# A change to a kernel

A Trainium2 kernel in raw Bass. Each change is traced through the code before it is run; then its result is given, and at the end why.

## The inputs

From the reference program:

~~~python
D_MODEL = 2048
BATCH = 1
SEQ = 512
DEPTH = 1
DEC_BATCH = 8
DEC_SEQ = 8
PAST_LEN = 512
PAGE_SIZE = 128
HEAD_DIM = 128
ATTN_HEADS = 8
DIL_GROUPS = ((128, 1), (512, 4), (2048, 16))
N_DIL = len(DIL_GROUPS)
ATTN_WIDTH = ATTN_HEADS * HEAD_DIM
QKV_WIDTH = N_DIL * ATTN_WIDTH
CHUNK = 128
GMLP_GROUPS = 8
GMLP_GROUP_DIM = 128
GMLP_WIDTH = GMLP_GROUPS * GMLP_GROUP_DIM
ROPE_THETA = 10000.0
LN_EPS = 1e-5
DN_ALPHA = float(2 * DEPTH) ** 0.25
DN_BETA = float(8 * DEPTH) ** -0.25
SPLIT_SIZES = (QKV_WIDTH, QKV_WIDTH, QKV_WIDTH, ATTN_WIDTH, GMLP_WIDTH, GMLP_WIDTH, GMLP_WIDTH, D_MODEL, D_MODEL)
SPLIT_POINTS = tuple(int(s) for s in np.cumsum(SPLIT_SIZES)[:-1])
IN_WIDTH = int(sum(SPLIT_SIZES))
kernel_name = "gated_dilated_attn_gmlp_deepnorm_step"
_drawn_inputs = setup_inputs
def setup_inputs(seed: int = 0) -> dict:
    key = jax.random.key(seed)
    ks = jax.random.split(key, 24)
    f32 = jnp.float32
    def nrm(k, shape, scale):
        return jax.random.normal(k, shape, f32) * scale
    inp = {}
    inp['x_prompt'] = nrm(ks[0], (BATCH, SEQ, D_MODEL), 1.0)
    inp['x_sample'] = nrm(ks[1], (DEC_BATCH, DEC_SEQ, D_MODEL), 1.0)
    for g, (win, _) in enumerate(DIL_GROUPS):
        keep = min(win, PAST_LEN)
        shp = (DEPTH, DEC_BATCH, keep, ATTN_HEADS, HEAD_DIM)
        inp['cache_k_w%d' % win] = nrm(ks[2 + 2 * g], shp, 1.0)
        inp['cache_v_w%d' % win] = nrm(ks[3 + 2 * g], shp, 1.0)
    inp['w_in'] = nrm(ks[8], (DEPTH, D_MODEL, IN_WIDTH), D_MODEL ** -0.5)
    inp['b_in'] = nrm(ks[9], (DEPTH, IN_WIDTH), 0.01)
    inp['w_s'] = nrm(ks[10], (DEPTH, GMLP_GROUPS, CHUNK, CHUNK), CHUNK ** -0.5)
    inp['b_s'] = 1.0 + nrm(ks[11], (DEPTH, GMLP_GROUPS, CHUNK), 0.1)
    inp['ln_v_g'] = 1.0 + nrm(ks[12], (DEPTH, GMLP_WIDTH), 0.05)
    inp['ln_v_b'] = nrm(ks[13], (DEPTH, GMLP_WIDTH), 0.02)
    inp['w_o_a'] = nrm(ks[14], (DEPTH, GMLP_WIDTH, D_MODEL), DN_BETA * GMLP_WIDTH ** -0.5)
    inp['w_o_b'] = nrm(ks[15], (DEPTH, ATTN_WIDTH, D_MODEL), DN_BETA * ATTN_WIDTH ** -0.5)
    inp['w_out'] = nrm(ks[16], (DEPTH, D_MODEL, D_MODEL), DN_BETA * D_MODEL ** -0.5)
    inp['ln_g'] = 1.0 + nrm(ks[17], (DEPTH, D_MODEL), 0.05)
    inp['ln_b'] = nrm(ks[18], (DEPTH, D_MODEL), 0.02)
    return inp
def setup_inputs(seed=0):
    import zlib
    import numpy as np
    out = dict(_drawn_inputs(seed))
    spreads = {}
    factors = {'cache_k_w128': 8.0,
     'cache_v_w128': 8.0,
     'cache_k_w512': 8.0,
     'cache_v_w512': 8.0,
     'cache_k_w2048': 8.0,
     'cache_v_w2048': 8.0,
     'b_in': 4.732,
     'b_s': 8.0,
     'ln_v_b': 2.754,
     'w_o_b': 3.869,
     'ln_b': 2.846}
    for name, (base, spread) in spreads.items():
        noise = np.random.default_rng([zlib.crc32(name.encode()), seed]).standard_normal(out[name].shape)
        drawn = base * np.exp(spread * noise) if base else spread * noise
        out[name] = __import__('jax').numpy.asarray(drawn.astype(out[name].dtype))
    for name, factor in factors.items():
        out[name] = (out[name] * factor).astype(out[name].dtype)
    return out
~~~

## The kernel

This version passes the check below. Parts that the changes do not touch are left out, as marked.

~~~python
from contextlib import ExitStack
import numpy as np
import concourse.bass as bass
from concourse import mybir
F32 = mybir.dt.float32
F32R = mybir.dt.float32r
ALU = mybir.AluOpType
ACT = mybir.ActivationFunctionType
P = 128
D = 2048
SEQ = 512
DEC_B = 8
DEC_T = 8
SAMP = DEC_B * DEC_T
TOK = SEQ + SAMP
HALF = TOK // 2
HEADS = 8
GROUPS = 3
KB = D // P
QB = 4
WIDTH = HEADS * P
IN_WIDTH = 136 * P
COL_K, COL_V = GROUPS * WIDTH, 2 * GROUPS * WIDTH
COL_ZB = 3 * GROUPS * WIDTH
COL_U, COL_VA, COL_ZA = COL_ZB + WIDTH, COL_ZB + 2 * WIDTH, COL_ZB + 3 * WIDTH
COL_GA = COL_ZB + 4 * WIDTH
COL_GB = COL_GA + D
PAST = 512
LN_EPS = 1e-5
ALPHA = float(2.0) ** 0.25
SCALE = float(P) ** -0.5
MASKED = -3.0e38
CACHED = 7 * P
NEW = GROUPS * SAMP
CHUNKS = 10
SLOTS = 4 * CHUNKS
LEAD = 3
Q_GATE = 9 * SLOTS
Q_A = Q_GATE + 7 * 8
Q_B = Q_A + 16 * 6
Q_OUT = Q_B + 16 * 6
Q_END = Q_OUT + 16 * 4
R_GATE = 9 * CHUNKS
R_A = R_GATE + 14
R_B = R_A + 16
R_OUT = R_B + 16
def slot_qk(i):
    return 18 + 3 * i
def slot_turn_p(i):
    return 20 + 3 * i
def slot_pv(i):
    return 22 + 3 * i
SLOT_PVS = [32, 33, 34, 35, 36, 36, 37, 37]
def turn_names(attends, kind):
    out = []
    for s in range(SLOTS):
        if attends:
            if s % 2 == 0 and s < 16:
                out += [(s, ("kt", s // 2, 0)), (s, ("kt", s // 2, 1))]
            for i in range(4):
                if s == slot_turn_p(i):
                    out += [(s, ("pt", i, 0)), (s, ("pt", i, 1))]
            if s == 30:
                out += [(s, ("pts", 0)), (s, ("pts", 1))]
        if kind == "head":
            for g in range(GROUPS):
                if s == 12 * g + 11:
                    out += [(s, ("k", g, 0)), (s, ("k", g, 1))]
                if s == 12 * g + 13:
                    out += [(s, ("v", g, 0)), (s, ("v", g, 1))]
        else:
            for j in range(8):
                if s == 4 * j + 5:
                    out += [(s, ("va", j, 0)), (s, ("va", j, 1))]
    return out
TURNS_FIRST = turn_names(False, "head")
TURNS_HEAD = turn_names(True, "head")
TURNS_GMLP = turn_names(True, "gmlp")
def turns_of(f):
    if isinstance(f, int) and f == 0:
        return TURNS_FIRST, 0
    before = len(TURNS_FIRST) + len(TURNS_HEAD) * (f - 1)
    return (TURNS_GMLP if isinstance(f, int) and f == 8 else TURNS_HEAD), before
TURNS_ALL = len(TURNS_FIRST) + 7 * len(TURNS_HEAD) + len(TURNS_GMLP)
SCORES = (["cache", "new", ("qk", 0), ("qk", 1), ("pv", 0), ("qk", 2), ("pv", 1), ("qk", 3),
           ("pv", 2), ("pv", 3), "cached_pv", "sample_out"])
N_SC = len(SCORES)
S_ATT = HEADS * N_SC
SIGNALLED = [n for n in SCORES if n not in ("cache", "cached_pv")]
N_SIG = len(SIGNALLED)
S_SIG = HEADS * N_SIG
CHAIN_FIRST, CHAIN_HEAD = 18, 34
GATE_TABLES = 16 * (5 + 4 + DEC_B)
def build(nc, x_prompt, x_sample, ck, cv, w_in, b_in, w_s, b_s, ln_v_g, ln_v_b, w_o_a, w_o_b,
# ... lines 95 to 97 left out
    yb_d = nc.dram_tensor("yb_scratch", (HEADS, P, TOK), F32, kind="Internal").ap()
    with ExitStack() as ctx:
        sem = lambda name: ctx.enter_context(nc.semaphore(name))
        place = [16512]
        top = 229344
        def sb(name, shape, dt=F32, at=None):
            size = 4 * int(np.prod(shape[1:]))
            if at is None:
                at = place[0]
                place[0] += -(-size // 32) * 32
            assert at + size <= top, (name, at + size)
            return nc.alloc_sbuf_tensor_at(name, list(shape), dt, offset=at)
# ... lines 110 to 125 left out
        pt = sb("pt", [P, 6 * P])
        ss = sb("ss", [SAMP, CACHED + NEW])
        pts = sb("pts", [P, 10, SAMP])
# ... lines 129 to 168 left out
        GQ = GROUPS * TOK
# ... lines 170 to 173 left out
        acc = ctx.enter_context(nc.psum_tensor("acc", [P, 2, 1024], F32))
        turn = ctx.enter_context(nc.psum_tensor("turn", [P, 2, 512], F32))
        scp = ctx.enter_context(nc.psum_tensor("scp", [P, 1024], F32))
# ... lines 177 to 183 left out
        x_loaded, first_in, consts = sem("x_loaded"), sem("first_in"), sem("consts")
# ... lines 185 to 187 left out
        turned, turn_read = sem("turned"), sem("turn_read")
        scored, score_read = sem("scored"), sem("score_read")
        keys_used = sem("keys_used")
# ... lines 191 to 203 left out
        out_turned, out_read = sem("out_turned"), sem("out_read")
# ... lines 205 to 209 left out
        def frame_cols(f, j):
            if isinstance(f, int) and f == 8:
                return COL_VA + j * P if j < 8 else (COL_U if j == 8 else COL_ZA)
            if j == 9:
                return COL_ZB + f * P
            return (0, COL_K, COL_V)[j % 3] + (j // 3) * WIDTH + f * P
        def frames(eng, frame):
            frame(0, 0)
            with eng.Fori(0, 3) as i:
                frame(2 * i + 1, 1)
                frame(2 * i + 2, 0)
            frame(7, 1)
            frame(8, 0)
        def score_no(f, name):
            return N_SC * (f - 1) + SCORES.index(name) + 1
        def signal_no(f, name):
            return N_SIG * (f - 1) + SIGNALLED.index(name) + 1
        @block.sync
        def _(sp):
            def load(q, u, src):
                if not (isinstance(q, int) and q < 4):
                    sp.wait_ge(w_split, q - 3)
                sp.dma_start(raw[:, u % 4, :, :], src).then_inc(w_loaded[u % 4], 16)
            def block_of(w, k, col):
                return w[0, k * P:(k + QB) * P, ds(col, P)].rearrange("(k p) n -> p k n", p=P)
# ... lines 235 to 237 left out
            def frame(f, par):
                for u in range(SLOTS):
                    load(SLOTS * f + u, u, block_of(w_in, QB * (u % 4), frame_cols(f, u // 4)))
# ... lines 241 to 259 left out
        def _(pool):
            pool.dma_start(ident[:], c_id).then_inc(first_in, 16)
            pool.dma_start(bn0[:], b_in[0, 0:P * P].rearrange("(c n) -> c n", n=P)).then_inc(first_in, 16)
            pool.dma_start(bn1[:], b_in[0, P * P:].rearrange("(c n) -> c n", n=P)).then_inc(first_in, 16)
            for dst, src in ((cos, c_cos), (sin, c_sin), (mask, c_mask), (smask, c_smask)):
                pool.dma_start(dst[:], src).then_inc(consts, 16)
            def frame(f, par):
                turns, t0 = turns_of(f)
                names = [n for _, n in turns]
                gmlp = isinstance(f, int) and f == 8
                def store(kind, g):
                    src = knat if kind == "k" else vN[par][g]
                    dst_p, dst_s = (nk_p, nk_s) if kind == "k" else (nv_p, nv_s)
                    stored = k_stored if kind == "k" else v_stored
                    pool.wait_ge(turn_read, t0 + names.index((kind, g, 1)) + 1)
                    if not (isinstance(f, int) and f == 0 and g == 0):
                        pool.wait_ge(stored, 32 * (GROUPS * f + g))
                    keep = dst_p[g].shape[2] // 4
                    pool.dma_start(dst_p[g][0, 0, :, ds(f, 1), :].rearrange("(i r) o d -> i r (o d)", r=4),
                                   src[P - keep:P, 0:4, :]).then_inc(stored, 16)
                    pool.dma_start(dst_s[g][0, :, :, ds(f, 1), :].rearrange("b t o d -> (b t) (o d)"),
                                   src[0:SAMP, 4, :]).then_inc(stored, 16)
                if not gmlp:
                    for g in range(GROUPS):
                        store("k", g)
                        store("v", g)
                else:
                    pool.wait_ge(k_stored, 32 * GROUPS * HEADS)
                    for j in range(8):
                        pool.wait_ge(acc_read, CHUNKS * f + j + 1)
                        if j > 0:
                            pool.wait_ge(turned, t0 + names.index(("va", j - 1, 0)) + 1)
                        pool.tensor_copy(knat[:, 0:4, :].rearrange("p c (r i) -> p c r i", r=4),
                                         stage[:, j % 2, 0:SEQ].rearrange("p (r c i) -> p c r i", r=4, c=4)
                                         ).then_inc(v_sorted, 1)
                if not (isinstance(f, int) and f == 0):
                    a = f - 1
                    pool.wait_ge(y_done, a + 1)
                    pool.dma_start(yb_d[ds(a, 1)].rearrange("o p c -> p (o c)"), yt[:]).then_inc(y_stored, 16)
# ... lines 299 to 311 left out
            pool.wait_ge(g_zero, 1)
            for b in range(DEC_B):
                pool.dma_start(w8n[8 * b:8 * b + 8, :, 8 * b:8 * b + 8],
                               w_s[0, :, 0:8, 0:8].rearrange("g i j -> i g j")).then_inc(g_loaded, 16)
# ... lines 316 to 329 left out
            def residual(n, s):
                pool.dma_start(xn[:, s, 0:4, :], x_res[:, :, ds(n * P, P)]).then_inc(xn_in[s], 16)
                pool.dma_start(xn[0:SAMP, s, 4, :], xs_res[:, ds(n * P, P)]).then_inc(xn_in[s], 16)
            residual(0, 0)
            residual(1, 1)
            with pool.Fori(0, 7) as i:
                for s in range(2):
                    pool.wait_ge(out_read, 4 * i + 2 * s + 2)
                    residual(2 * i + s + 2, s)
            for c in range(5):
                rows = P if c < 4 else SAMP
                dst = (y_prompt[0].rearrange("(i r) d -> r i d", r=4)[c] if c < 4
                       else y_sample.rearrange("b t d -> (b t) d"))
                pool.wait_ge(o_norm, c + 1)
                pool.dma_start(dst, res[0:rows, c, :]).then_inc(o_stored, 16)
        @block.tensor
        def _(pe):
            def quarter(q, u, ks, mh, ml, p, first, last):
                pe.wait_ge(w_split, q + 1)
                for n, k in enumerate(ks):
                    for t, (w, x) in enumerate(((wh, mh), (wh, ml), (wl, mh))):
                        for h in range(2):
                            done = pe.matmul(accv[p][:, h, :], w[:, u % 4, n, :], x[:, k, h * HALF:(h + 1) * HALF],
                                             start=(first and n == 0 and t == 0),
                                             stop=(last and n == QB - 1 and t == 2))
                done.then_inc(w_used, 1)
            def turn_blocks(t0, names, name, pairs):
                n = names.index(name)
                if not (isinstance(t0, int) and t0 + n < 2):
                    pe.wait_ge(turn_read, t0 + n - 1)
                if pairs[0][2:] != (P, P):
                    pe.wait_ge(first_in, 16 * 3)
                bank = n % 2
                for cols, src, rows, width in pairs:
                    done = pe.transpose(turn[0:width, bank, cols:cols + rows], src, ident[0:rows, 0:rows])
                done.then_inc(turned, 1)
            pe.wait_ge(first_in, 16 * 3)
            pe.transpose(turn[:, 0, 0:P], bn0[:], ident[:])
            pe.transpose(turn[:, 0, P:P + 8], bn1[:], ident[0:8, 0:8]).then_inc(b_turned, 1)
            pe.wait_ge(x_loaded, 16 * 5)
            for k in range(KB):
                if k >= 2:
                    pe.wait_ge(x_split, k - 1)
                for r in range(4):
                    pe.transpose(acc[:, k % 2, r * P:(r + 1) * P], xn0[:, r, k * P:(k + 1) * P], ident[:])
                pe.transpose(acc[:, k % 2, SEQ:TOK], xn0[0:SAMP, 4, k * P:(k + 1) * P],
                             ident[0:SAMP, 0:SAMP]).then_inc(x_turned, 1)
            pe.wait_ge(x_split, KB)
            pe.wait_ge(b_ready, 1)
            def frame(f, par):
                turns, t0 = turns_of(f)
                names = [n for _, n in turns]
                attends = not (isinstance(f, int) and f == 0)
                gmlp = isinstance(f, int) and f == 8
                old = 1 - par
                def bank_free(name):
                    if not (isinstance(f, int) and f == 1 and name == "cache"):
                        pe.wait_ge(score_read, score_no(f, name) - 1)
                def keys_turned(b):
                    pe.wait_ge(cache_in[b % 2], 96 * (6 * (f - 1) + b // 2 + 1))
                    for part, tiles in enumerate(((0, 1, 2), (3, 4, 5, 6))):
                        turn_blocks(t0, names, ("kt", b, part),
                                    [(n * P, cache[:, b % 2, t, :], P, P) for n, t in enumerate(tiles)])
                def cache_scores(b):
                    if b == 0:
                        bank_free("cache")
                        pe.wait_ge(q_spread, GROUPS * f)
                    pe.wait_ge(turn_read, t0 + names.index(("kt", b, 1)) + 1)
                    for g, c0, c1, at in ((0, 0, P, 0), (2, P, 3 * P, P), (1, 3 * P, CACHED, 4 * P)):
                        done = pe.matmul(scp[0:SAMP, at:at + c1 - c0], qz[:, g, SAMP * b:SAMP * b + SAMP],
                                         kt[:, c0:c1], start=(b == 0 and g != 2), stop=(b == DEC_B - 1),
                                         skip_group_check=True)
                    done.then_inc(keys_used, 1)
                def new_scores():
                    bank_free("new")
                    for g in range(GROUPS):
                        done = pe.matmul(scp[0:SAMP, g * SAMP:(g + 1) * SAMP], qT[old][g][:, SEQ:TOK],
                                         kT[old][g][:, SEQ:TOK], start=True, stop=True)
                    done.then_inc(scored, 1)
                def prompt_scores(i):
                    bank_free(("qk", i))
                    cols = slice(i * P, (i + 1) * P)
                    pe.matmul(scp[:, 0:SEQ], qT[old][0][:, cols], kT[old][0][:, 0:SEQ], start=True, stop=True)
                    for g in (1, 2):
                        done = pe.matmul(scp[:, SEQ + (g - 1) * P:SEQ + g * P], qT[old][g][:, cols],
                                         kT[old][g][:, cols], start=True, stop=True)
                    done.then_inc(scored, 1)
                def prompt_out(i):
                    bank_free(("pv", i))
                    pe.wait_ge(turn_read, t0 + names.index(("pt", i, 1)) + 1)
                    for n in range(6):
                        g, tile = (0, n) if n < 4 else (n - 3, i)
                        done = pe.matmul(scp[:, 0:P], vN[old][g][:, tile, :], pt[:, n * P:(n + 1) * P],
                                         start=(n == 0), stop=(n == 5))
                    done.then_inc(scored, 1)
                def cached_out(b):
                    if b == 0:
                        bank_free("cached_pv")
                        pe.wait_ge(turn_read, t0 + names.index(("pts", 1)) + 1)
                    slot = b % 4
                    use = 6 * (f - 1) + (4 if b < 4 else 5) + 1 if slot < 2 else 2 * (f - 1) + b // 4 + 1
                    pe.wait_ge(cache_in[slot], 96 * use)
                    for n in range(7):
                        done = pe.matmul(scp[0:DEC_T, b * P:(b + 1) * P], pts[:, n, DEC_T * b:DEC_T * (b + 1)],
                                         cache[:, slot, n, :], start=(n == 0), stop=(n == 6))
                    done.then_inc(pv_used, 1)
                def sample_out():
                    bank_free("sample_out")
                    for g in range(GROUPS):
                        pe.matmul(scp[:, SEQ:SEQ + SAMP], vN[old][g][0:SAMP, 4, :], pts[0:SAMP, 7 + g, :],
                                  start=(g == 0), stop=(g == GROUPS - 1))
                    for b in range(DEC_B):
                        done = pe.transpose(scp[:, DEC_T * b:DEC_T * (b + 1)], osm[:, b * P:(b + 1) * P],
                                            ident[0:DEC_T, 0:DEC_T])
                    done.then_inc(scored, 1)
                for s in range(SLOTS):
                    q = SLOTS * f + s
                    j = s // 4
                    if s % 4 == 0:
                        if not (isinstance(f, int) and f == 0 and j < 2):
                            pe.wait_ge(acc_read, CHUNKS * f + j - 1)
                    quarter(q, s, range(QB * (s % 4), QB * (s % 4) + QB), xh, xl, j % 2, s % 4 == 0, s % 4 == 3)
                    if attends:
                        if s % 2 == 0 and 2 <= s <= 16:
                            cache_scores(s // 2 - 1)
                        if s % 2 == 0 and s < 16:
                            keys_turned(s // 2)
                        if s == 17:
                            new_scores()
                        for i in range(4):
                            if s == slot_qk(i):
                                prompt_scores(i)
                            if s == slot_turn_p(i):
                                pe.wait_ge(normed, 5 * (f - 1) + i + 2)
                                for part in range(2):
                                    turn_blocks(t0, names, ("pt", i, part),
                                                [((n - 4 * part) * P, sc[:, n * P:(n + 1) * P], P, P)
                                                 for n in (range(4) if part == 0 else range(4, 6))])
                            if s == slot_pv(i):
                                prompt_out(i)
                        if s == 30:
                            turn_blocks(t0, names, ("pts", 0),
                                        [(n * SAMP, ss[:, n * P:(n + 1) * P], SAMP, P) for n in range(7)])
                            turn_blocks(t0, names, ("pts", 1),
                                        [(g * SAMP, ss[:, CACHED + g * SAMP:CACHED + (g + 1) * SAMP], SAMP, SAMP)
                                         for g in range(GROUPS)])
                        for b in range(DEC_B):
                            if s == SLOT_PVS[b]:
                                cached_out(b)
                        if s == 38:
                            sample_out()
                    if not gmlp:
                        for g in range(GROUPS):
                            if s == 12 * g + 11:
                                pe.wait_ge(roped, 2 * GROUPS * f + 2 * g + 2)
                                turn_blocks(t0, names, ("k", g, 0),
                                            [(c * P, kT[par][g][:, c * P:(c + 1) * P], P, P) for c in range(4)])
                                turn_blocks(t0, names, ("k", g, 1), [(0, kT[par][g][:, SEQ:TOK], P, SAMP)])
                            if s == 12 * g + 13:
                                pe.wait_ge(acc_read, CHUNKS * f + 3 * g + 3)
                                src = stage[:, (3 * g + 2) % 2, :]
                                turn_blocks(t0, names, ("v", g, 0),
                                            [(c * P, src[:, c * P:(c + 1) * P], P, P) for c in range(4)])
                                turn_blocks(t0, names, ("v", g, 1), [(0, src[:, SEQ:TOK], P, SAMP)])
                    else:
                        for n in range(8):
                            if s == 4 * n + 5:
                                pe.wait_ge(acc_read, CHUNKS * f + n + 1)
                                pe.wait_ge(v_sorted, n + 1)
                                src = stage[:, n % 2, :]
                                turn_blocks(t0, names, ("va", n, 0), [(c * P, knat[:, c, :], P, P) for c in range(4)])
                                turn_blocks(t0, names, ("va", n, 1), [(0, src[:, SEQ:TOK], P, SAMP)])
            frames(pe, frame)
            def mix(g):
                pe.wait_ge(score_read, S_ATT + 3 + g)
                for c in range(4):
                    pe.matmul(scp[:, c * P:(c + 1) * P], vn[:, c, g * P:(g + 1) * P], wct[:, g, :],
                              start=True, stop=True)
                pe.matmul(scp[:, SEQ:SEQ + SAMP], vn[0:SAMP, 4, g * P:(g + 1) * P], w8[:, g, :],
                          start=True, stop=True).then_inc(scored, 1)
            def gate_pair(i, g):
                for s in range(8):
# ... lines 512 to 518 left out
                    if g is None and s >= 6:
                        pe.wait_ge(score_read, S_ATT + s - 6)
                        for n in range(4):
                            done = pe.transpose(scp[:, n * P:(n + 1) * P], wss[:, 4 * (s - 6) + n, :], ident[:])
                        done.then_inc(scored, 1)
                    if i == 1 and s == 0:
                        pe.wait_ge(score_read, S_ATT + 2)
                        for n in range(8):
                            done = pe.transpose(scp[0:SAMP, n * SAMP:(n + 1) * SAMP], w8n[:, n, :],
                                                ident[0:SAMP, 0:SAMP])
                        done.then_inc(scored, 1)
                    if g is not None and s == 6:
                        pe.wait_ge(v_norm, 5)
# ... lines 532 to 542 left out
                            pe.wait_ge(acc_read, R_A)
                            pe.wait_ge(y_split, 8)
                        else:
                            pe.wait_ge(merged, n_merged + 2 * i + half)
                        if first_b and half == 0:
                            pe.wait_ge(yb_split, 8)
                    if v < 4:
                        quarter(q, s, range(QB * v, QB * v + QB), xh, xl, 0, v == 0, v == 3)
                    else:
                        quarter(q, s, range(QB * (v - 4), QB * (v - 4) + QB), yh, yl, 1, v == 4, v == 5)
                    if first_a and s < 2:
                        mix(6 + s)
            branch_pair(0, Q_A, R_A, 0, True, False)
            with pe.Fori(1, 8) as i:
                branch_pair(i, Q_A, R_A, 0, False, False)
            branch_pair(0, Q_B, R_B, 16, False, True)
            with pe.Fori(1, 8) as i:
                branch_pair(i, Q_B, R_B, 16, False, False)
            def out_turn(n, p):
                pe.wait_ge(acc_read, R_OUT + n + 1)
                for part in range(2):
                    if not (isinstance(n, int) and n == 0):
                        pe.wait_ge(out_read, 2 * n + part - 1)
                        if part == 1:
                            pe.wait_ge(first_in, 16 * 3)
                    src = stage[:, p, :]
                    if part == 0:
                        for c in range(4):
                            done = pe.transpose(turn[:, 0, c * P:(c + 1) * P], src[:, c * P:(c + 1) * P], ident[:])
                    else:
                        done = pe.transpose(turn[0:SAMP, 1, 0:P], src[:, SEQ:TOK], ident[:])
                    done.then_inc(out_turned, 1)
            def out_pair(i, first):
                for s in range(8):
                    p = s // 4
                    if s % 4 == 0:
                        if first:
                            pe.wait_ge(acc_read, R_OUT) if p == 0 else pe.wait_ge(merged, 32)
                        else:
                            pe.wait_ge(acc_read, R_OUT + 2 * i + p - 1)
                    if first and p == 0:
                        pe.wait_ge(m_split, QB * (s + 1))
                    quarter(Q_OUT + 8 * i + s, s, range(QB * (s % 4), QB * (s % 4) + QB), xh, xl, p,
                            s % 4 == 0, s % 4 == 3)
                    if s % 4 == 1 and not (first and p == 0):
                        out_turn(2 * i + p - 1, 1 - p)
# ... lines 589 to 593 left out
        def _(act):
            def rounded(c0, u):
                q = 4 * c0 + u
                act.wait_ge(w_loaded[u % 4], 16 * (c0 + u // 4 + 1))
                if not (isinstance(q, int) and q < 4):
                    act.wait_ge(w_used, q - 3)
                nc.scalar.activation(wh[:, u % 4, :, :], raw[:, u % 4, :, :], ACT.Copy).then_inc(w_round, 1)
            def ahead(c0, u):
                rounded(c0, u + LEAD)
            def read_acc(q_end, p, out, func, col):
                act.wait_ge(w_used, q_end)
                nc.scalar.activation(out.rearrange("p (h c) -> p h c", h=2), accv[p], func,
                                     bias=bias[:, ds(col, 1)]).then_inc(acc_read, 1)
# ... lines 607 to 614 left out
            def load_cache(h, src, b, slot):
                dst = cache[:, slot, :, :]
                rows = [c[0, b, :, ds(h, 1), :].rearrange("n o d -> n (o d)") for c in src]
                act.dma_start(dst[:, 0, :], rows[0]).then_inc(cache_in[slot], 16)
                act.dma_start(dst[:, 3:7, :], rows[1].rearrange("(i r) d -> i r d", r=4)).then_inc(cache_in[slot], 16)
                by_class = rows[2].rearrange("(i v u r) d -> v r i u d", v=2, u=2, r=4)
                for r in range(4):
                    act.dma_start(dst[32 * r:32 * r + 32, 1:3, :], by_class[0, r]).then_inc(cache_in[slot], 16)
            def frame(f, par):
# ... lines 624 to 627 left out
                def turn_out(n):
                    name = names[n]
                    bank = n % 2
                    act.wait_ge(turned, t0 + n + 1)
                    if name[0] == "kt":
                        b, part = name[1:]
                        if part == 0 and not (isinstance(f, int) and f == 1 and b == 0):
                            act.wait_ge(keys_used, 8 * (f - 1) + b)
                        out, src = ((kt[:, 0:3 * P], turn[:, bank, 0:3 * P]) if part == 0
                                    else (kt[:, 3 * P:CACHED], turn[:, bank, :]))
                    elif name[0] == "pt":
                        i, part = name[1:]
                        if part == 0 and i > 0:
                            act.wait_ge(scored, signal_no(f, ("pv", i - 1)))
                        out, src = ((pt[:, 0:4 * P], turn[:, bank, :]) if part == 0
                                    else (pt[:, 4 * P:6 * P], turn[:, bank, 0:2 * P]))
# ... lines 644 to 656 left out
                    else:
# ... lines 658 to 661 left out
                        out, src = ((vn[:, 0:4, cols], turn[:, bank, :].rearrange("p (c d) -> p c d", c=4)) if part == 0
                                    else (vn[0:SAMP, 4, cols], turn[0:SAMP, bank, 0:P]))
                    nc.scalar.activation(out, src, ACT.Copy).then_inc(turn_read, 1)
                for s in range(SLOTS):
                    q = SLOTS * f + s
# ... lines 667 to 672 left out
                    if s % 4 == 0 and j >= 0:
                        if not gmlp:
                            if j == 0 and attends:
                                act.wait_ge(turned, t0)
                            if j == 1 and attends:
                                act.wait_ge(roped, 2 * GROUPS * f)
                            if j in (2, 3, 5, 6, 8):
                                act.wait_ge(roped, 2 * GROUPS * f + {2: 1, 3: 2, 5: 3, 6: 4, 8: 5}[j])
                            if j in (4, 7):
                                act.wait_ge(turned, t0 + names.index(("v", j // 3 - 1, 1)) + 1)
                        else:
                            act.wait_ge(turned, t0) if j < 2 else act.wait_ge(turned, t0 + names.index(("va", j - 2, 1)) + 1)
                            if j == 1:
                                act.wait_ge(roped, 2 * GROUPS * HEADS)
# ... lines 687 to 693 left out
                    if attends:
# ... lines 695 to 703 left out
                        if 2 <= (s + 3) // 2 < DEC_B and s % 2 == 1:
                            b = (s + 3) // 2
                            act.wait_ge(turned, t0 + names.index(("kt", b - 2, 1)) + 1)
                            load_cache(f - 1, ck, b, b % 2)
                        if 17 <= s < 21:
                            b = s - 17
                            if b < 2:
                                act.wait_ge(turned, t0 + names.index(("kt", 6 + b, 1)) + 1)
                            else:
                                act.wait_ge(pv_used, 8 * (f - 1))
# ... lines 714 to 724 left out
            def gate_pair(i, g):
                for s in range(8):
                    q = Q_GATE + 8 * i + s
                    ahead(Q_GATE // 4 + 2 * i, s)
                    if s == 0:
                        if g is None:
                            act.wait_ge(turned, TURNS_ALL)
                        else:
                            act.wait_ge(gated, i)
# ... lines 734 to 742 left out
            def y_rounded(g):
                act.wait_ge(y_ready, g + 1)
                nc.scalar.activation(yh[:, ds(g, 1), :], ym[:], ACT.Copy).then_inc(y_round, 1)
# ... lines 746 to 776 left out
            def read_out(n, q_end, p):
                act.wait_ge(w_used, q_end)
                if isinstance(n, int) and n < 2:
                    act.wait_ge(merged, 32)
                else:
                    act.wait_ge(out_turned, 2 * n - 2)
                nc.scalar.activation(stage[:, p, :].rearrange("p (h c) -> p h c", h=2), accv[p],
                                     ACT.Copy).then_inc(acc_read, 1)
# ... lines 785 to 812 left out
        def _(dve):
# ... lines 814 to 816 left out
                def mark(self, ins):
                    self.n += 1
                    ins.then_inc(chain, 1)
                def then(self, ins):
                    self.mark(ins)
                    self.wait()
                def wait(self):
                    dve.wait_ge(chain, self.base + self.n)
            links = Links()
            def split(q, u):
                dve.wait_ge(w_round, q + 1)
                v.tensor_tensor(wl[:, u % 4, :, :], raw[:, u % 4, :, :], wh[:, u % 4, :, :].bitcast(F32),
                                ALU.subtract).then_inc(w_split, 1)
            def ahead(q, u):
                split(q + LEAD, u + LEAD)
            v.memset(qz[:], 0.0).then_inc(zeroed, 1)
            for k in range(KB):
                dve.wait_ge(x_round, k + 1)
                v.tensor_tensor(xl[:, k, :], acc[:, k % 2, 0:TOK], xh[:, k, :].bitcast(F32),
                                ALU.subtract).then_inc(x_split, 1)
            for q in range(LEAD):
                split(q, q)
            dve.wait_ge(consts, 16 * 4)
            dve.wait_ge(zeroed, 1)
            def frame(f, par):
                attends = not (isinstance(f, int) and f == 0)
                gmlp = isinstance(f, int) and f == 8
                links.n = 0
                links.base = 0 if not attends else CHAIN_FIRST + CHAIN_HEAD * (f - 1)
                def rope_rows(j):
                    st = stage[:, j % 2, :]
                    dve.wait_ge(acc_read, CHUNKS * f + j + 1)
                    if not (isinstance(f, int) and f == 0 and j == 0):
                        dve.wait_ge(roped, 2 * GROUPS * f + 2 * (j // 3) + j % 3)
                    links.mark(v.tensor_tensor(rot[0:64, :], st[64:P, :], sin[64:P, :], ALU.mult))
                    links.then(v.tensor_tensor(rot[64:P, :], st[0:64, :], sin[0:64, :], ALU.mult))
                def rope_sum(j):
                    st = stage[:, j % 2, :]
                    dst = (qT if j % 3 == 0 else kT)[par][j // 3]
                    links.then(v.tensor_tensor(dst, st, cos[:], ALU.mult))
                    v.tensor_tensor(dst, dst, rot[:], ALU.add).then_inc(roped, 1)
                def negate(rows, c):
                    v.tensor_scalar(small[0:rows, c:c + 1], small[0:rows, c - 1:c], -1.0, None,
                                    ALU.mult).then_inc(biased, 1)
                def normalise(tile, rows, c):
                    links.then(v.reciprocal(small[0:rows, c + 1:c + 2], small[0:rows, c:c + 1]))
                    v.tensor_scalar(tile, tile, small[0:rows, c + 1:c + 2], None, ALU.mult).then_inc(normed, 1)
                def masked(out, scores, add, top):
                    return v.tensor_tensor_reduce(out, scores, add, SCALE, MASKED, ALU.add, ALU.max, top)
                for s in range(SLOTS):
                    q = SLOTS * f + s
                    ahead(q, s)
                    if attends:
                        if s == 17:
                            dve.wait_ge(keys_used, DEC_B * f)
                            dve.wait_ge(consts, 16 * 4)
                            links.mark(masked(ss[:, 0:3 * P], scp[0:SAMP, 0:3 * P], smask[:, 0:3 * P],
                                              small[0:SAMP, 0:1]))
                            masked(ss[:, 3 * P:CACHED], scp[0:SAMP, SEQ:2 * SEQ], smask[:, 3 * P:CACHED],
                                   small[0:SAMP, 1:2]).then_inc(score_read, 1)
                        if s == 18:
                            dve.wait_ge(scored, signal_no(f, "new"))
                            dve.wait_ge(consts, 16 * 4)
                            masked(ss[:, CACHED:], scp[0:SAMP, 0:NEW], smask[:, CACHED:],
                                   small[0:SAMP, 2:3]).then_inc(score_read, 1)
                            links.wait()
                            dve.wait_ge(score_read, score_no(f, "new"))
                            links.then(v.tensor_reduce(small[0:SAMP, 3:4], small[0:SAMP, 0:3],
                                                       mybir.AxisListType.X, ALU.max))
                            negate(SAMP, 4)
                        if s == 19:
                            dve.wait_ge(expd, 5 * (f - 1) + 1)
                            normalise(ss[:], SAMP, 5)
                        for i in range(4):
                            if s == slot_qk(i) + 1:
                                if i > 0:
                                    dve.wait_ge(turned, turns_of(f)[1] + [n for _, n in turns_of(f)[0]].index(("pt", i - 1, 1)) + 1)
                                dve.wait_ge(scored, signal_no(f, ("qk", i)))
                                dve.wait_ge(consts, 16 * 4)
                                links.mark(masked(sc[:, 0:SEQ], scp[:, 0:SEQ], mask[:, (3 - i) * P:(7 - i) * P],
                                                  small[:, 16:17]))
                                masked(sc[:, SEQ:], scp[:, SEQ:SEQ + 2 * P], mask[:, 7 * P:],
                                       small[:, 17:18]).then_inc(score_read, 1)
                                links.wait()
                                dve.wait_ge(score_read, score_no(f, ("qk", i)))
                                links.then(v.tensor_tensor(small[:, 18:19], small[:, 16:17], small[:, 17:18], ALU.max))
                                negate(P, 19)
                            if s == slot_turn_p(i):
                                dve.wait_ge(expd, 5 * (f - 1) + i + 2)
                                normalise(sc[:], P, 20)
                            if s == slot_pv(i) + 1:
                                if i == 0:
                                    dve.wait_ge(acc_read, CHUNKS * f)
                                    if not (isinstance(f, int) and f == 1):
                                        dve.wait_ge(y_stored, 16 * (f - 1))
                                dve.wait_ge(scored, signal_no(f, ("pv", i)))
                                cols = slice(i * P, (i + 1) * P)
                                v.tensor_tensor(yt[:, cols], scp[:, 0:P], zt[:, cols], ALU.mult).then_inc(score_read, 1)
                        if s == 38:
                            dve.wait_ge(pv_used, 8 * f)
                            v.tensor_copy(osm[:], scp[0:DEC_T, :]).then_inc(score_read, 1)
                        if s == 39:
                            dve.wait_ge(scored, signal_no(f, "sample_out"))
                            links.then(v.tensor_copy(otmp[:], scp[:, SEQ:SEQ + SAMP]))
                            v.tensor_tensor(otmp[:], otmp[:], scp[:, 0:SAMP], ALU.add).then_inc(score_read, 1)
                            dve.wait_ge(score_read, score_no(f, "sample_out"))
                            v.tensor_tensor(yt[:, SEQ:TOK], otmp[:], zt[:, SEQ:TOK], ALU.mult).then_inc(y_done, 1)
                    if not gmlp:
# ... lines 925 to 929 left out
                        if s == 38:
                            dve.wait_ge(roped, 2 * GROUPS * f + 2 * GROUPS)
                            for g in range(GROUPS):
                                dst = qz[:, g, :].rearrange("p (b c) -> p b c", c=SAMP + DEC_T)[:, :, 0:DEC_T]
                                src = qT[par][g][:, SEQ:TOK].rearrange("p (b t) -> p b t", b=DEC_B)
                                v.tensor_copy(dst, src).then_inc(q_spread, 1)
                    elif s >= 35:
                        c = s - 35
                        if c == 0:
                            dve.wait_ge(turn_read, TURNS_ALL)
                            links.then(v.memset(vmv[:], 1.0))
                        rows = P if c < 4 else SAMP
                        for h in range(2):
                            links.then(v.bn_stats(vstat[0:rows, c, h, :], vn[0:rows, c, h * 512:(h + 1) * 512]))
                quota = CHAIN_FIRST if not attends else CHAIN_HEAD
                if not gmlp:
                    assert links.n == quota, (links.n, quota)
            frames(dve, frame)
            def mixed(g):
                dve.wait_ge(scored, S_SIG + 3 + g + 1)
                if not (isinstance(g, int) and g == 0):
                    dve.wait_ge(y_split, g)
# ... lines 952 to 956 left out
                v.tensor_tensor(ym[:, SEQ:TOK].rearrange("p (b t) -> p b t", b=DEC_B),
                                scp[:, SEQ:SEQ + SAMP].rearrange("p (b t) -> p b t", b=DEC_B),
                                bs[:, :, 0:DEC_T].broadcast_to([P, DEC_B, DEC_T]), ALU.add).then_inc(score_read, 1)
                dve.wait_ge(y_mixed, g + 1)
                dve.wait_ge(score_read, S_ATT + 3 + g + 1)
                v.tensor_tensor(ym[:], ym[:], tg[:, ds(g, 1), :], ALU.mult).then_inc(y_ready, 1)
            def y_rest(g):
                dve.wait_ge(y_ready, g + 1)
                dve.wait_ge(y_round, g + 1)
                v.tensor_tensor(yl[:, ds(g, 1), :], ym[:], yh[:, ds(g, 1), :].bitcast(F32),
                                ALU.subtract).then_inc(y_split, 1)
            def normalise_v(c):
                rows = P if c < 4 else SAMP
                t = vn[0:rows, c, :]
                links.then(v.tensor_scalar(t, t, vmv[0:rows, c, 0:1], vmv[0:rows, c, 1:2], ALU.subtract, ALU.mult))
                links.then(v.tensor_tensor(t, t, lnvg[0:rows, :], ALU.mult))
                v.tensor_tensor(t, t, lnvb[0:rows, :], ALU.add).then_inc(v_norm, 1)
            links.base, links.n = links.base + links.n, 0
            for s in range(8):
# ... lines 976 to 992 left out
                if s == 7:
                    dve.wait_ge(scored, S_SIG + 1)
                    v.tensor_tensor(wct[:, 0:4, :], scp[:, 0:SEQ].rearrange("p (g i) -> p g i", g=4),
                                    tri[:].rearrange("p (o i) -> p o i", o=1).broadcast_to([P, 4, P]),
                                    ALU.mult).then_inc(score_read, 1)
            def gate_pair(i, g):
                for s in range(8):
                    ahead(Q_GATE + 8 * i + s, s)
                    if s == 0 and isinstance(g, int):
                        dve.wait_ge(scored, S_SIG + 2)
                        v.tensor_tensor(wct[:, 4:8, :], scp[:, 0:SEQ].rearrange("p (g i) -> p g i", g=4),
                                        tri[:].rearrange("p (o i) -> p o i", o=1).broadcast_to([P, 4, P]),
# ... lines 1005 to 1007 left out
                    if s == 1 and isinstance(g, int):
                        dve.wait_ge(scored, S_SIG + 3)
                        v.tensor_tensor(w8[:], scp[0:SAMP, 0:8 * SAMP].rearrange("p (g i) -> p g i", g=8),
                                        tri8[:].rearrange("p (o i) -> p o i", o=1).broadcast_to([SAMP, 8, SAMP]),
# ... lines 1012 to 1066 left out
            def residual(n, p, uses):
                dve.wait_ge(xn_in[p], 32 * uses)
                for part, (rows, c0, c1) in enumerate(((P, 0, 4), (SAMP, 4, 5))):
                    dve.wait_ge(out_turned, 2 * n + part + 1)
                    v.scalar_tensor_tensor(out=res[0:rows, c0:c1, ds(n * P, P)], in0=xn[0:rows, p, c0:c1, :],
                                           scalar=ALPHA, in1=turn[0:rows, part, 0:(c1 - c0) * P]
                                           .rearrange("p (c d) -> p c d", d=P),
                                           op0=ALU.mult, op1=ALU.add).then_inc(out_read, 1)
            def statistics(n):
                dve.wait_ge(out_read, 2 * n + 2)
                for c in range(5):
                    rows = P if c < 4 else SAMP
                    v.bn_stats(rstat[0:rows, c, ds(n, 1), :], res[0:rows, c, ds(n * P, P)]).then_inc(o_stats, 1)
# ... lines 1080 to 1121 left out
def tables():
    i, r = np.meshgrid(np.arange(P), np.arange(4), indexing="ij")
    prompt = (4 * i + r).T.reshape(-1)
    sample = PAST + np.tile(np.arange(DEC_T), DEC_B)
# ... lines 1126 to 1134 left out
    t = np.tile(np.arange(DEC_T), DEC_B)[:, None]
# ... lines 1136 to 1152 left out
_INS = ["x_prompt", "x_sample", "cache_k_w128", "cache_k_w512", "cache_k_w2048", "cache_v_w128", "cache_v_w512",
        "cache_v_w2048", "w_in", "b_in", "w_s", "b_s", "ln_v_g", "ln_v_b", "w_o_a", "w_o_b", "w_out", "ln_g", "ln_b"]
_KEEPS = (128, 512, 512)
def kernel(**inputs):
# ... lines 1157 to 1160 left out
    def given(name, a):
        arrays[name] = np.ascontiguousarray(a)
        return nc.dram_tensor(name, arrays[name].shape, F32, kind="ExternalInput").ap()
# ... lines 1164 to 1171 left out
    o = {n: nc.dram_tensor("out_" + n, s, F32, kind="ExternalOutput").ap() for n, s in shapes.items()}
# ... lines 1173 to 1180 left out
~~~

## The check

Each version is built for the chip and then run in the instruction-level simulator with its race detector on. The run must end, and the outputs must be finite and agree with the reference within bounds. A version can fail by a data race, a semaphore race, a deadlock, NaN or inf, wrong values, a read of memory that it has not written, or a refusal by the build. The simulator fills memory that was never written with NaN and refuses most reads of bytes that still belong to an earlier tile.

## Change 1, to the kernel above

~~~diff
--- before.py
+++ after.py
@@ -60,7 +60,7 @@
             for i in range(4):
                 if s == slot_turn_p(i):
                     out += [(s, ("pt", i, 0)), (s, ("pt", i, 1))]
-            if s == 30:
+            if s == slot_pv(3):
                 out += [(s, ("pts", 0)), (s, ("pts", 1))]
         if kind == "head":
             for g in range(GROUPS):
@@ -355,10 +355,8 @@
                 done.then_inc(w_used, 1)
             def turn_blocks(t0, names, name, pairs):
                 n = names.index(name)
-                if not (isinstance(t0, int) and t0 + n < 2):
-                    pe.wait_ge(turn_read, t0 + n - 1)
-                if pairs[0][2:] != (P, P):
-                    pe.wait_ge(first_in, 16 * 3)
+                if n % 2 == 0 and (t0 + n > 0 if isinstance(t0, int) else name[0] != "pts"):
+                    pe.wait_ge(turn_read, t0 + n)
                 bank = n % 2
                 for cols, src, rows, width in pairs:
                     done = pe.transpose(turn[0:width, bank, cols:cols + rows], src, ident[0:rows, 0:rows])
@@ -467,7 +465,7 @@
                                                  for n in (range(4) if part == 0 else range(4, 6))])
                             if s == slot_pv(i):
                                 prompt_out(i)
-                        if s == 30:
+                        if s == slot_pv(3):
                             turn_blocks(t0, names, ("pts", 0),
                                         [(n * SAMP, ss[:, n * P:(n + 1) * P], SAMP, P) for n in range(7)])
                             turn_blocks(t0, names, ("pts", 1),
@@ -561,10 +559,8 @@
             def out_turn(n, p):
                 pe.wait_ge(acc_read, R_OUT + n + 1)
                 for part in range(2):
-                    if not (isinstance(n, int) and n == 0):
-                        pe.wait_ge(out_read, 2 * n + part - 1)
-                        if part == 1:
-                            pe.wait_ge(first_in, 16 * 3)
+                    if part == 0 and not (isinstance(n, int) and n == 0):
+                        pe.wait_ge(out_read, 2 * n)
                     src = stage[:, p, :]
                     if part == 0:
                         for c in range(4):
@@ -841,6 +837,8 @@
             def frame(f, par):
                 attends = not (isinstance(f, int) and f == 0)
                 gmlp = isinstance(f, int) and f == 8
+                turns, t0 = turns_of(f)
+                names = [n for _, n in turns]
                 links.n = 0
                 links.base = 0 if not attends else CHAIN_FIRST + CHAIN_HEAD * (f - 1)
                 def rope_rows(j):
@@ -865,18 +863,23 @@
                     return v.tensor_tensor_reduce(out, scores, add, SCALE, MASKED, ALU.add, ALU.max, top)
                 for s in range(SLOTS):
                     q = SLOTS * f + s
+                    if attends and s == 17:
+                        dve.wait_ge(keys_used, DEC_B * f)
+                    if attends and s == 18:
+                        dve.wait_ge(scored, signal_no(f, "new"))
+                    for i in range(4):
+                        if attends and s == slot_qk(i) + 1:
+                            if i > 0:
+                                dve.wait_ge(turned, t0 + names.index(("pt", i - 1, 1)) + 1)
+                            dve.wait_ge(scored, signal_no(f, ("qk", i)))
                     ahead(q, s)
                     if attends:
                         if s == 17:
-                            dve.wait_ge(keys_used, DEC_B * f)
-                            dve.wait_ge(consts, 16 * 4)
                             links.mark(masked(ss[:, 0:3 * P], scp[0:SAMP, 0:3 * P], smask[:, 0:3 * P],
                                               small[0:SAMP, 0:1]))
                             masked(ss[:, 3 * P:CACHED], scp[0:SAMP, SEQ:2 * SEQ], smask[:, 3 * P:CACHED],
                                    small[0:SAMP, 1:2]).then_inc(score_read, 1)
                         if s == 18:
-                            dve.wait_ge(scored, signal_no(f, "new"))
-                            dve.wait_ge(consts, 16 * 4)
                             masked(ss[:, CACHED:], scp[0:SAMP, 0:NEW], smask[:, CACHED:],
                                    small[0:SAMP, 2:3]).then_inc(score_read, 1)
                             links.wait()
@@ -889,10 +892,6 @@
                             normalise(ss[:], SAMP, 5)
                         for i in range(4):
                             if s == slot_qk(i) + 1:
-                                if i > 0:
-                                    dve.wait_ge(turned, turns_of(f)[1] + [n for _, n in turns_of(f)[0]].index(("pt", i - 1, 1)) + 1)
-                                dve.wait_ge(scored, signal_no(f, ("qk", i)))
-                                dve.wait_ge(consts, 16 * 4)
                                 links.mark(masked(sc[:, 0:SEQ], scp[:, 0:SEQ], mask[:, (3 - i) * P:(7 - i) * P],
                                                   small[:, 16:17]))
                                 masked(sc[:, SEQ:], scp[:, SEQ:SEQ + 2 * P], mask[:, 7 * P:],
~~~

### Trace

1. Hunks in order.
- `turn_names`: `("pts", 0/1)` moves from slot 30 to `slot_pv(3)` = 22+9 = 31.
- `turn_blocks`: the wait `turn_read >= t0+n-1` on every turn becomes `turn_read >= t0+n` on even n only, skipped for "pts" when t0 is not a Python int. The repeated `first_in` wait goes.
- PE frame: the pts transposes move to slot 31.
- `out_turn`: `out_read >= 2n+part-1` becomes `out_read >= 2n` on part 0 only. Its `first_in` wait goes.
- DVE frame: `turns, t0, names` are added. The waits on `keys_used`, `scored` and `turned` move ahead of `ahead(q, s)`. Repeated `consts` waits go.

2. Order of names against issue. In a head frame the entries near the move are slot 29 `pt 3`, slot 31 `pts`, slot 35 `k 2`, slot 37 `v 2`. PE at 31 issues `prompt_out(3)`, then pts 0 and pts 1. In the gmlp frame, slot 29 has pt 3 then va 6, slot 31 pts, slot 33 va 7. Both lists keep the PE order.

3. Parity. TURNS_FIRST has 3*4 = 12 entries. TURNS_HEAD has 16+8+2+12 = 38. TURNS_GMLP has 16+8+2+16 = 42. All are even, and every name comes as a pair, so part 0 always has even n (bank 0) and part 1 odd n (bank 1). The bank `n % 2` alternates across frames too. The totals are unchanged, so `TURNS_ALL` stands.

4. Does an odd turn still find its bank free? Take n=7, bank 1: the last user is turn 5, read when turn_read reaches t0+6. Turn 6 waited `turn_read >= t0+6`, and PE issues turn 7 after it. Bank 1 is free. For even n=6 the last user of bank 0 is turn 4, needing t0+5; t0+6 is stronger. First trip: t0=0, n=0 has no wait and n=1 none, where the old code had none either. At n=2 the condition 0+2 > 0 gives a wait for 2. Frame 1 starts in the loop with t0 an expression, n=0 named kt, so it waits for t0. This closes.

5. The skipped pts wait. In the loop frames (f 1 to 6), does anything order pts 0 after the reads of both banks? `prompt_out(3)` in the same slot, earlier in PE order, does `pe.wait_ge(turn_read, t0 + names.index(("pt", i, 1)) + 1)`. The entry after ("pt",3,1) is ("pts",0), because no k or v falls at 29 or 30. The value is therefore exactly t0+n. In frame 8, va 6 lies between and that wait would be two short, but f=8 is an int, t0 is an int, and the explicit wait is issued. Frame 7 is an int as well. The omission is covered.

6. Can the stronger even wait deadlock? The old odd turn n+1 waited `t0+(n+1)-1` = t0+n. The pair therefore already needed the same count before finishing; only part 0 now waits as well. For a cycle, ACT would need part 0 of the new pair before it reads the old pair. `turn_out(n)` waits `turned >= t0+n+1`, its own turn only. The tightest place is slot 23, where pt 1 and k 1 are both issued: old k 1 part 1 already waited for both pt 1 reads in that slot. No new cycle appears here.

7. Moving pts to 31 narrows the gap to `cached_out(0)` at slot 32, which waits for turn_read past ("pts",1). Will ACT have read by then? The ACT lines that choose when `turn_out` runs are left out. They cannot be quoted, but slot 23 bounds the passing schedule: reads of slot 23 turns must be possible before PE leaves slot 23. ACT's `ahead(s)` waits `w_used` only for quarters before s. If ACT follows the slot in the name list, then at 31 or 32 it needs quarters 30 or 31 complete, and PE completes those before it blocks at 32. The `pts` branch of `turn_out` is also left out. No printed line makes slot 31 too late.

8. Data for pts: `ss` is normalised at DVE slot 19. PE's wait `normed >= 5(f-1)+5` at slot 29 (i=3) covers the first of the five. The next write to `ss` is at slot 17 of the next frame, after `keys_used >= 8(f+1)`, which PE raises well after its slot 31 transposes. Width is 7*64 = 448 columns, inside a 512-column bank.

9. The removed `first_in` wait. PE already does `pe.wait_ge(first_in, 16 * 3)` before its first transpose, and `ident` has no printed later writer. The removed waits could change nothing in value. DVE likewise does `dve.wait_ge(consts, 16 * 4)` before the frames, with mask and smask loaded once.

10. `out_turn`. For n=0 part 0 skips the wait as before, and part 1 had none before. For n=1 part 0 waits out_read >= 2, that is both halves of residual 0, so bank 0 and bank 1 are free. Middle n=8 waits 16; last n=15 waits 30. The old part 1 needed 2n too. DVE's `residual(n)` needs only its own out_turned 2n+1 and 2n+2, so no cycle. The calls in `out_pair` keep their arguments.

11. DVE waits moved before the split. Can PE need split(q+3) to raise what DVE awaits at slot s? At s=17, splits up to slot 19 are done; `keys_used` 8f comes from PE slot 16, needing quarter 16. At s=18, "new" is from PE 17, whose `bank_free` needs the cache read done at DVE 17. At s=19, qk 0 is from PE 18, with splits up to 21 done. At s=22, pt 0 turned at PE 20 (normed at DVE 20) and qk 1 at PE 21. At s=25, qk 2 from PE 24 needs pv 0 read at DVE 23, and pv 0 is PE 22. At s=28, qk 3 from PE 27 needs pv 1 read at DVE 26; splits reach 30. Each time PE lags the split frontier by three.

12. The other route is through ACT and SP: a load for slot X+3 waits for split up to slot X-1, and ACT at X needs that load. With splits at s+2, this route does not hold ACT at s, and PE at s-1 needs no more. SP is not held early either.

13. Do the moved waits uncover a hazard between DVE operations? At s=19 the waits stood between `normalise(ss)` and the masked qk 0. The former writes `ss` and small column 6, the latter writes `sc` and small 16, 17. They do not overlap. The scp reads still follow the `scored` waits in program order, and the `sc` rewrite still follows `turned`. `links.wait()` and the `score_read` waits before each reduction remain, so read-after-write through `small` is kept. The chain counts are untouched.

14. Names: `t0` on DVE is 0 for f=0, an expression in the loop; `t0 + names.index(...) + 1` equals the old formula. No new operand or tensor appears.

15. Weighing: no fault found. The riskiest access is the unguarded pts 0 transpose into bank 0 in loop frames; `prompt_out(3)`'s wait on ("pt",3,1) closes it. The remaining doubt is the left-out ACT schedule for slot 31. The forecast is a pass.

Verdict before the run: it passes the check (chance of passing: 88 in 100).

### Result

The version passed the check.

## Why change 1 passed

A near version failed with a data race:

~~~text
PsumBankConflict: PSUM bank conflict (core 0): PE WRITE(turn) and the earlier Activation READ(turn) both use PSUM bank 4, partitions 0-31, and nothing orders them: the earlier instruction is Activation instruction #1557 and engine PE is only synchronized with Activation instructions through #1556.
Prior Instruction I-21215 : ACT Activation wait:S[turned]>=315 out=[dt.float32@vn_76_set+768:[[5120, 128], [1024, 4], [1, 128]]] in=[dt.float32@turn_set:[[1024, 128], [1, 512]], 0, 1, 0] func=ActivationFunctionType.Copy  update:S[turn_read]++1
[cut]
~~~

From that version to this one (the hunks that bear on the fault; 4 others are left out):

~~~diff
--- before.py
+++ after.py
@@ -356,5 +356,5 @@
             def turn_blocks(t0, names, name, pairs):
                 n = names.index(name)
-                if n % 2 == 0 and name[0] != "pts" and not (isinstance(t0, int) and t0 + n == 0):
+                if n % 2 == 0 and (t0 + n > 0 if isinstance(t0, int) else name[0] != "pts"):
                     pe.wait_ge(turn_read, t0 + n)
                 bank = n % 2
~~~

The weak place is `("pts", 0)`, which writes `turn` bank 0 and, in frames 1 to 6, has no wait of its own. There `("pt", 3, 1)` is the entry just before it. `prompt_out(3)`, earlier on PE in slot 31, waits `turn_read` to t0 + index + 1, which is exactly t0 + n.

Frame 8 differs. `va 6` is queued in slot 29 after pt 3: pt 3 holds n = 34, 35, `va 6` holds 36, 37 and pts holds 38, 39. With t0 = 12 + 7·38 = 278, `prompt_out(3)` waits only for 314. The condition `t0 + n > 0 if isinstance(t0, int)` adds a wait for 278 + 38 = 316, past both `va 6` reads.

The near version skipped every "pts". Its message names the Activation read with `turned>=315`, so n = 36, with output at `vn` + 768 = 6·128. That is `va 6` part 0, in bank 0 of `turn` (bank 4 after the four banks of `acc`). PE was synchronized through #1556, likely the read of `("pt", 3, 1)`; the racing PE write is the `("pts", 0)` transpose, because the next writer of that bank, `va 7` part 0 at n = 40, waits for 278 + 40 = 318.

The deciding rule comes from the message, and the skill's PSUM page agrees: different engines' accesses to one bank and quadrant must be ordered, since the hardware does not arbitrate.

The trace in hindsight. The forecast was right. Step 5 decided it: it found that `prompt_out(3)` gives exactly t0 + n in the loop frames, that in frame 8 it "would be two short" (314 against 316), and that the int branch adds the wait. The near run confirms that gap. Step 3's 12, 38 and 42, the `out_turn` values of step 10 and the split frontiers of step 11 recount correctly. One clause of step 10 is false: `residual(n)` on DVE does not need only its own `out_turned`, since it also does `dve.wait_ge(xn_in[p], 32 * uses)`. For n of 2 or more, Pool issues those loads after `out_read` reaches 2n - 2, which residual n - 2 supplies, so the conclusion of no cycle stands. Step 7 rested on the left-out ACT schedule in `turn_out` and `frame`; the pass settles its doubt about slot 31, as it does the deadlock doubts of steps 6, 11 and 12 in the simulator.

To carry over. When a bank-reuse wait is dropped because another wait is said to imply it, recount that implied value in every kind of frame, including the one where an extra turn sits between the two.
